# A change to a kernel

A Trainium2 kernel in raw Bass. Each change is traced through the code before it is run; then its result is given, and at the end why.

## The inputs

From the reference program:

~~~python
D_MODEL = 1024
BATCH = 1
SEQ = 512
DEPTH = 2
N_MIXERS = 2
N_A_LAYERS = (DEPTH + 1) // 2
N_B_LAYERS = DEPTH // 2
DIL_CONFIGS = ((128, 1), (512, 4), (2048, 16))
N_GROUPS = len(DIL_CONFIGS)
A_HEADS = 8
A_HEAD_DIM = 128
A_WIDTH = A_HEADS * A_HEAD_DIM
A_QKV_COLS = 3 * N_GROUPS * A_WIDTH
B_HEADS = 8
Q_LORA = 256
KV_LORA = 128
NOPE_DIM = 128
ROPE_DIM = 64
V_DIM = 128
QK_DIM = NOPE_DIM + ROPE_DIM
B_IN_COLS = Q_LORA + KV_LORA + ROPE_DIM
D_FF = 4 * D_MODEL
ROPE_THETA = 10000.0
EPS = 1e-6
Q_BLOCK = 128
NEG_FILL = -1e30
POOL_WINDOWS = (2, 4, 8, 16)
N_POOL_GROUPS = 4
POOL_GROUP_DIM = D_MODEL // 16
POOL_WIDTH = N_POOL_GROUPS * POOL_GROUP_DIM
HEAD_DIM = 64
N_Q_HEADS = D_MODEL // 128
N_KV_HEADS = 2
GROUP = N_Q_HEADS // N_KV_HEADS
Q_WIDTH = N_Q_HEADS * HEAD_DIM
KV_WIDTH = N_KV_HEADS * HEAD_DIM
WINDOW = 128
ROT_DIM = HEAD_DIM // 4
ROPE_THETA_2 = 500000.0
CONV_WIDTH = D_MODEL // 4
CONV_K = 3
N_BRANCHES = 3
FFN_K = 3
ALPHA = (2 * DEPTH) ** 0.25
def setup_inputs(seed=0):
    out = dict(first_inputs(seed))
    for name, value in second_inputs(seed + 1).items():
        if name != "x":
            out[name + "_2"] = value
    return out
def setup_inputs(seed=0):
    import zlib
    import numpy as np
    out = dict(_drawn_inputs(seed))
    spreads = {}
    factors = {'a_q_gain': 6.308,
     'a_k_gain': 5.762,
     'b_q_a_gain': 8.0,
     'b_kv_a_gain': 2.864,
     'b_q_gain': 8.0,
     'b_k_gain': 8.0,
     'pool_scale_2': 2.824,
     'attn_sinks_2': 59.568}
    for name, (base, spread) in spreads.items():
        noise = np.random.default_rng([zlib.crc32(name.encode()), seed]).standard_normal(out[name].shape)
        drawn = base * np.exp(spread * noise) if base else spread * noise
        out[name] = __import__('jax').numpy.asarray(drawn.astype(out[name].dtype))
    for name, factor in factors.items():
        out[name] = (out[name] * factor).astype(out[name].dtype)
    return out
~~~

## The kernel

This version passes the check below. Parts that the changes do not touch are left out, as marked.

~~~python
from contextlib import ExitStack, contextmanager
import numpy as np
import concourse.bass as bass
from concourse import mybir
F32 = mybir.dt.float32
F32R = mybir.dt.float32r
BF16 = mybir.dt.bfloat16
I32 = mybir.dt.int32
ALU = mybir.AluOpType
ACT = mybir.ActivationFunctionType
AX_X = mybir.AxisListType.X
P = 128
S = 512
D = 1024
KT = D // P
SLAB = 1024
# ... lines 17 to 20 left out
NSQ = 4
A_HEADS, A_GROUPS = 8, 3
# ... lines 23 to 25 left out
UP_SETS = D_FF2 // P // 2
DEPTH2 = 2
ALPHA = float((2 * 2) ** 0.25)
A_SCALE = 128.0 ** -0.5
B_SCALE = 192.0 ** -0.5
H_SCALE = 64.0 ** -0.5
# ... lines 32 to 42 left out
L_POOL, L_CONV, L_LN1G, L_LN1B, L_LN2G, L_LN2B, L_SINK = 0, 2, 8, 16, 24, 32, 40
L_TAPS = 48
N_LPAR = L_TAPS + 3 * 4 * UP_SETS
L_MIX = N_LPAR
N_LALL = N_LPAR + 2 * P
A_PAIR = dict(slab=18, group=6, sq=12, qk=12)
M_STEPS, M_PER = 32, 8
def m_round_at(pair):
    return max(M_PER * (pair - 1) - 1, 0)
def m_at(j, lag):
# ... lines 53 to 63 stand in the diff
    def __add__(self, k):
        return Pos(self.n + k, self.terms)
    def inside(self, per, i):
# ... lines 67 to 69 left out
    def value(self, k=0):
        v = self.n + k
        for per, i in self.terms:
            v = i * per + v
        return v
# ... lines 75 to 83 left out
        self.at = {name: Pos(0) for name in self.NAMES}
    def take(self, name, k=1):
        at = self.at[name]
        self.at[name] = at + k
        return at
# ... lines 89 to 117 left out
def add_waits(eng, sem, pos, k=0):
    if pos.terms or pos.n + k > 0:
        eng.wait_ge(sem, pos.value(k))
def block_program(nc, n_slabs, x_in, weights, consts, tables, masks_a, swaps_a, gains, table_h, layer_in, posn, out):
    with ExitStack() as ctx:
        def sb(name, shape, dt=F32):
            return ctx.enter_context(nc.sbuf_tensor(name, shape, dt))
        def sem(name):
            return ctx.enter_context(nc.semaphore(name))
        XT = sb("XT", [P, KT, S])
        HH = sb("HH", [P, KT, S], F32R)
        HL = sb("HL", [P, KT, S], F32R)
        MH = sb("MH", [P, KT, S], F32R)
        ML = sb("ML", [P, KT, S], F32R)
# ... lines 132 to 136 left out
        lpar = sb("lpar", [P, N_LALL])
# ... lines 138 to 140 left out
        arena = sb("arena", [P, 44 * S + 256])
        arena_r = nc.alloc_sbuf_tensor_at("arena_r", [P, 44 * S + 256], F32R, offset=arena_at)
        def tiles_r(at, n):
            return arena_r[:, at * S:(at + n) * S]
        def tiles(at, n=1):
            return arena[:, at * S:(at + n) * S]
        def tiles3(at, n):
            return tiles(at, n).rearrange("p (n s) -> p n s", s=S)
# ... lines 149 to 156 left out
        sq = tiles3(7, NSQ)
# ... lines 158 to 184 left out
        vM2 = tuple(tiles(at, 2).rearrange("p (t s) -> p t s", s=256) for at in (40, 9))
        rs_k = (tiles3(13, 2), tiles3(23, 20)[:, 0:20:19, :])
        smM, pTM = tuple(tiles(18 + n) for n in range(3)), tiles3(21, 2)
        XS = tiles3(26, 8)
        XS4 = XS.rearrange("p (n k) s -> p n k s", k=2)
# ... lines 190 to 200 stand in the diff
        mask_h = arena[:, 4 * S:4 * S + 256]
        posf = tiles(22)
# ... lines 203 to 205 left out
        wsum = arena[:, 8 * S:8 * S + 2 * UP].rearrange("p (n s) -> p n s", s=UP)
        pooled = tiles3(11, 2)
        mg = tiles3(5, 8)
        ycv = tiles3(5, 8)
        hfH = tiles3(13, NHF)
        xc, gb = tiles3(16, 2), tiles3(18, 2)
        sg = tiles3(16, 4)
# ... lines 213 to 218 stand in the diff
        kzH = tiles3(32, 2)
        vzH = tiles(34, 2).rearrange("p (h t s) -> p h t s", h=2, s=P)
        vtH = tiles(36)
        smH = tiles3(36, 3)
# ... lines 223 to 240 left out
        split_src, split_hi, split_done = sem("split_src"), sem("split_hi"), sem("split_done")
# ... lines 242 to 265 left out
        ln_var, x_final = sem("ln_var"), sem("x_final")
        ln_last, ln_sum, sq_half = sem("ln_last"), sem("ln_sum"), sem("sq_half")
        off_ready, centred = sem("off_ready"), sem("centred")
        rs_half, src_half, hi_half = sem("rs_half"), sem("src_half"), sem("hi_half")
        dve_held, pe_held = sem("dve_held"), sem("pe_held")
# ... lines 271 to 276 stand in the diff
            eng.sem_inc(sem, 1)
        def bank(g, n):
# ... lines 279 to 307 left out
        def tw_bank(g, n):
            return ps[:, 4 * g.mod(2) + n, :].rearrange("p (n t) -> p n t", t=256)
# ... lines 310 to 328 left out
        def _(sp):
# ... lines 330 to 355 left out
        def _(pool):
# ... lines 357 to 367 left out
        def _(act):
# ... lines 369 to 384 left out
            def high_parts(first, k, widths=(SLAB,)):
                for j in range(k):
                    w = widths[j % len(widths)]
                    high_part(first + j, w)
                    less_high_part(first + j, w)
            def set_of(nslab, between=None, at=0, done=0):
                g, s = c.take("group"), c.take("slab", nslab)
                if done:
                    high_parts(s + (SLOTS + done), nslab - done)
                elif between is not None:
                    high_parts(s + SLOTS, at)
                    between()
                    high_parts(s + (SLOTS + at), nslab - at)
                else:
                    high_parts(s + SLOTS, nslab)
                return g, s + (nslab - 1)
            def write_high(dst, src, s):
                act.wait_ge(split_src, s.value(1))
                act_f(dst, src, ACT.Copy).then_inc(split_hi, 1)
# ... lines 404 to 555 left out
            def a_pair(pair, before, second):
                q = c.take("qk", 12)
                if pair:
                    g0, last = a_finish(pair - 1, before)
# ... lines 560 to 562 left out
                g1, last = a_next(g0, n0, q)
                n1 = a_results(g1, 1, last, lambda: high_parts(last + SLOTS, 1))
                g2, last = a_next(g1, n1, q + 4)
                n2 = a_results(g2, 2, last, lambda: high_parts(last + SLOTS, 1))
                g, last = a_next(g2, n2, q + 8)
                wait_used(act, last)
                act_f(vA[:, :, :], ps[:, 4 * g.mod(2):4 * g.mod(2) + 4, :], ACT.Copy).then_inc(acc_free[g.mod(2)], FREE)
# ... lines 570 to 577 left out
                act_f(vB[64:P, 0:4, :], src[0:64], ACT.Copy)
                act_f(vB[0:64, 1:5, :], src[64:P], ACT.Copy).then_inc(ap_v, 1)
                high_parts(s + (SLOTS + 1), 1)
                return g
# ... lines 582 to 590 stand in the diff
                act.drain()
                act.wait_ge(split_done, sp.value(2 * i))
                act_f(hf2, tw_out, ACT.Square)
                act_f(MH[:, 2 * i:2 * i + 2, :], tw_out, ACT.Square).then_inc(split_hi, 2)
            def scaled_highs(last_up, layer):
# ... lines 596 to 598 left out
                act_f(HH[:, 1:KT:2, 256:S], XS[:, 1:KT:2, 256:S], ACT.Copy).then_inc(xs_hi, 1)
            def sum_high(n, layer):
                act.wait_ge(xs_sum, 4 * layer + n + 1)
                if n == 0:
                    dst = HH[:, 0:KT:2, 256:S]
                else:
# ... lines 605 to 611 stand in the diff
                        s = c.take("split", 4)
                        for t in range(4):
                            wait_taken(act, g, t + 1)
                            if t >= NHF:
                                act.wait_ge(split_done, (s + t).value(1 - NHF))
                            else:
                                add_waits(act, split_done, s, 0)
                            act_f(hf[:, t % NHF, :], relu[:, t % 2, :], ACT.Square)
                            act_f(MH[:, 4 * half + t, :], relu[:, t % 2, :], ACT.Square).then_inc(split_hi, 1)
# ... lines 621 to 624 left out
                    high_parts(s0 + 13, 3)
                def twist_quarter(q):
                    s, k, sp = c.take("slab", 8), k0 + 4 * (q - 1), c.take("split", 8)
# ... lines 628 to 634 stand in the diff
                        twist_square(k, i, sp)
                    high_parts(s + 12, 4)
                for q in range(4):
# ... lines 638 to 660 left out
            _, last = a_finish(A_HEADS // 2 - 1, before)
# ... lines 662 to 692 left out
            def m_gained(b, n, first, pair, gain):
                return act_f(m_in[pair % 2][:, first:first + n, :], ps[:, b:b + n, :], ACT.Identity,
                             scale=par[:, gain:gain + 1])
# ... lines 696 to 795 left out
            def closing(nslab, beta, end=False):
                g, s, gl = c.take("group"), c.take("slab", nslab) + SLOTS, c.take("group")
                n, ln = c.take("sq", KT), c.take("ln")
# ... lines 799 to 823 left out
                for k, at in enumerate(HALVES):
# ... lines 825 to 827 left out
                    act_f(rsH[:, at], rsH[:, at], ACT.Exp, scale=-0.5).then_inc(ts_ready if k else rs_half, 1)
                p = c.take("split", KT)
                if not end:
                    act.wait_ge(src_half, ln.value(1))
                    act_f(HH[:, 0, first], XT[:, 0, first], ACT.Identity, bias=lpar[:, beta:beta + 1])\
                        .then_inc(hi_half, 1)
                for t in range(KT):
                    act.wait_ge(split_src, (p + t).value(1))
                    bias = lpar[:, beta + t:beta + t + 1]
                    if t == 0 and not end:
                        act_f(HH[:, 0, second], XT[:, 0, second], ACT.Identity, bias=bias).then_inc(split_hi, 1)
                        less_high_part(s + (nslab - 2))
                        continue
                    if end:
                        act_f(XT[:, t, :], XT[:, t, :], ACT.Identity, bias=bias).then_inc(x_final, 1)
                        continue
                    act_f(HH[:, t, :], XT[:, t, :], ACT.Identity, bias=bias).then_inc(split_hi, 1)
                    if t in (1, 4, 6):
# ... lines 846 to 855 stand in the diff
                    for t in range(4):
                        tap = L_TAPS + 4 * (2 * UP_SETS + first + k) + t
                        act_f(ycv[:, yb + t, :], bank(g, t), ACT.Identity, scale=lpar[:, tap:tap + 1])\
                            .then_inc(y_ready, 1)
                    for t in range(2):
                        wait_taken(act, g, t + 1)
                        act_f(silu[:, t, :], ycv[:, yb + t, :], ACT.Silu).then_inc(silu_ready, 1)
                    for t in range(2):
                        write_high(MH[:, 2 * k + t, :], hfH[:, t, :], s + t)
# ... lines 865 to 871 stand in the diff
                g, last = set_of(4, done=2 if layer else 0)
                act.wait_ge(h_ready, hl.value(1))
                act.dma_start(lpar[:, :], layer_in[layer]).then_inc(layer_load, 16)
                wait_used(act, last)
                for dst, t in ((u[:, 0, 16:UP], 0), (u[:, 1, 16:UP], 1), (xc[:, 0, :], 2), (xc[:, 1, :], 3)):
                    act_f(dst, bank(g, t), ACT.Copy).then_inc(acc_free[g.mod(2)], 1)
                g, last = set_of(2)
                wait_used(act, last)
                act_f(qh[:, 4, :], bank(g, 0), ACT.Copy).then_inc(kq_ready, 1)
                act_f(vtH, bank(g, 1), ACT.Copy).then_inc(vt_ready, 1)
                gkv = g
                def values_out():
                    act.wait_ge(vt_turned, hl.value(1))
                    vps = bank(gkv, 2).rearrange("p (t s) -> p t s", s=P)
                    act_f(vzH[:, 0, :, 0:64], vps[:, :, 0:64], ACT.Copy).then_inc(acc_free[gkv.mod(2)], 1)
                    act_f(vzH[:, 1, :, 64:P], vps[:, :, 64:P], ACT.Copy).then_inc(acc_free[gkv.mod(2)], 2)
                g, last = set_of(4, values_out, 2)
                wait_used(act, last)
                for t in range(4):
                    act_f(qh[:, t, :], bank(g, t), ACT.Copy).then_inc(kq_ready, 1)
                g, last = set_of(4)
# ... lines 893 to 907 left out
                def exp_heads(j, a):
# ... lines 909 to 912 left out
                    for h in range(2):
                        op = act_f(smH[:, j % 3, h * w:(h + 1) * w], smH[:, j % 3, h * w:(h + 1) * w], ACT.Exp,
                                   scale=H_SCALE, bias=col[:, b + 16 + h:b + 17 + h],
# ... lines 916 to 975 left out
        def _(pe):
# ... lines 977 to 1002 left out
            def features(nslab, xh, xl, ready, first=0, n_tiles=4, width=512, per_slab=2, between=None, at=1, inside=None,
                         high_ready=None):
                n_k = nslab * per_slab
                def body(g, slot, k, kt):
                    if kt == 0 and high_ready is not None:
                        for n, at in enumerate(HALVES):
                            high_ready(n)
                            for t in range(n_tiles):
                                for w in (wh, wl):
                                    mm(bank(g, t)[:, at], w[:, slot, t * P:(t + 1) * P], xh[:, first, at],
                                       start=n == 0 and w is wh, stop=False, skip_group_check=True)
                        ready(0)
                        for t in range(n_tiles):
                            mm(bank(g, t), wh[:, slot, t * P:(t + 1) * P], xl[:, first, :], start=False, stop=False,
                               skip_group_check=True)
                        return None
                    ready(kt)
                    for t in range(n_tiles):
                        at = k * width + t * P
                        for w, x in ((wh, xh), (wh, xl), (wl, xh)):
                            op = mm(bank(g, t), w[:, slot, at:at + P], x[:, first + kt, :],
                                    start=(kt == 0 and w is wh and x is xh), stop=(kt == n_k - 1 and w is wl),
                                    skip_group_check=high_ready is not None)
                    return op
                return slab_set(nslab, per_slab, body, between, at, inside)
# ... lines 1028 to 1102 left out
            def a_output(g, pair, unit):
# ... lines 1104 to 1108 left out
                for _, half, layout, i, _, _ in steps:
                    for b in range(2):
# ... lines 1111 to 1115 left out
                        first, last = unit % 4 == half == b == 0, unit % 4 == 3 and half == b == 1
# ... lines 1117 to 1127 left out
            def a_pair(pair, ready, again, between, before):
# ... lines 1129 to 1133 left out
                g2 = features(4, HH, HL, nothing, inside=lambda kt: a_sums(g1, 3 * pair + 1, kt))
                tokens(4, 2, 512, lambda x, kt, t: x[:, kt, t:S:4], inside=lambda kt: a_sums(g2, 3 * pair + 2, kt))
                gs = c.take("group")
                a_scores(gs, pair, 0, q)
# ... lines 1138 to 1144 stand in the diff
                    x_hi, x_lo = right
                    w_hi_lo = left
                    for n, (w, x) in enumerate(((0, x_hi), (0, x_lo), (1, x_hi))):
                        op = mm(tw_bank(g, at // 2)[:, at % 2, :], w_hi_lo[w], x, start=opens and n == 0,
                                stop=closes and n == 2, skip_group_check=True)
                    return op
                for j in range(2):
                    slot = (s + j).mod(SLOTS)
                    wait_low(s + j)
                    for p in range(2):
                        n = 2 * j + p
                        opens, closes = n == 0, n == 3
                        def given(block):
                            at = 256 * block + P * p
                            return wh[:, slot, at:at + P], wl[:, slot, at:at + P]
                        def made(m):
                            return (t_hi[k % 2][:, m, j, P * p:P * p + P], t_lo[k % 2][:, m, j, P * p:P * p + P])
# ... lines 1162 to 1180 stand in the diff
                for q in range(4):
                    s = c.take("split", 8)
                    if q == 0:
                        features(4, HH, HL, split_ready(s1), between=norm_sum, at=2)
                        scale_read()
                        features(4, HH, HL, nothing)
                    else:
# ... lines 1188 to 1194 stand in the diff
            g = c.take("group")
            pe.wait_ge(warm_ready, 1)
            for _ in range(6):
                mm(bank(g, 3), warm[:, 0:P], warm, start=True, stop=True)
            s1, s2 = c.take("split", KT), c.take("split", KT)
# ... lines 1200 to 1222 left out
            s1 = c.take("split", KT)
# ... lines 1224 to 1235 left out
            s1 = c.take("split", 3)
# ... lines 1237 to 1359 left out
            def closing(nslab, xh, xl, end=False):
                g, s, gl = c.take("group"), c.take("slab", nslab), c.take("group")
                ln, n = c.take("ln"), c.take("sq", KT)
# ... lines 1363 to 1399 left out
                for k, b in enumerate((2, 0)):
                    pe.wait_ge(ln_sum, ln.times(2).value(k + 1))
# ... lines 1402 to 1412 left out
            def high_of(s, ln=None):
                def wait(half):
                    if half == 0 and ln is not None:
                        pe.wait_ge(hi_half, ln.value(1))
                    else:
                        pe.wait_ge(split_hi, s.value(1))
# ... lines 1419 to 1428 stand in the diff
            for layer in turns(c, DEPTH2, H_LAYER):
                hl = c.take("hl")
                entered = c.at["split"] + (-KT)
                features(4, HH, HL, split_ready(entered),
                         high_ready=high_of(entered, c.at["ln"] + (-1) if layer else None))
                def rotate(g, first, n):
                    for t in range(n):
                        pe.wait_ge(kq_ready, hl.times(5).value(first + t + 1))
                        mm(bank(g, t), rot_w, qh[:, (first + t + 4) % 5, :], start=True, stop=True).then_inc(rot_done, 1)
                def turn_values(g):
                    pe.wait_ge(vt_ready, hl.value(1))
# ... lines 1440 to 1485 left out
                def transpose(j):
                    if j > 0:
                        pe.wait_ge(att_c, (a + j).value(0))
                    pe.wait_ge(att_n, (a + j).value(1))
                    for b in range(blocks(j)):
                        op = nc.tensor.transpose(h_turned(gate, b * P, P), smH3[j % 3][:, b * P:(b + 1) * P], ident)
                    op.then_inc(att_t, 1)
# ... lines 1493 to 1505 left out
                done = gate_tiles(8, GATE_LEAD - 8)
                for i in range(H_STEPS + 3):
                    if i < H_STEPS:
                        score(i)
                    done = gate_tiles(done, gate_tiles_at(i))
# ... lines 1511 to 1529 left out
        def _(dve):
# ... lines 1531 to 1621 left out
            def residual(nslab, half, scale=None):
                g, s = c.take("group"), c.take("slab", nslab)
                dve.drain()
                wait_used(dve, s + (nslab - 1))
                for t in range(4):
                    x = XT[:, 4 * half + t, :]
                    if scale is None:
                        op = v.tensor_tensor(x, bank(g, t), x, ALU.add)
                    else:
                        op = v.scalar_tensor_tensor(out=x, in0=x, scalar=scale, in1=bank(g, t), op0=ALU.mult, op1=ALU.add)
                    op.then_inc(acc_free[g.mod(2)], 1)
# ... lines 1633 to 1743 left out
            def twist_raw(k, s):
                n = s.mod(SLOTS)
                for m in range(2):
                    dve.wait_ge(w_load[n + m], s.div(SLOTS).times(16).value(16))
                dve.drain()
                b12, b11, b21, b22 = (raw[:, n:n + 2, 256 * m:256 * m + 256] for m in range(4))
                v.tensor_tensor(t_raw[:, 0], b12, b11, ALU.subtract)
                v.tensor_tensor(t_raw[:, 1], b22, b12, ALU.subtract)
                dve.drain()
                v.tensor_tensor(t_raw[:, 2], b22, t_raw[:, 0], ALU.subtract)
                dve.drain()
                v.tensor_tensor(t_raw[:, 3], b21, t_raw[:, 2], ALU.subtract).then_inc(tw_raw, 1)
# ... lines 1756 to 1773 stand in the diff
                at = slice(2 * i, 2 * i + 2)
                v.tensor_tensor(ML[:, at, :], hf2, MH[:, at, :], ALU.subtract).then_inc(split_done, 2)
# ... lines 1776 to 1781 left out
            def input_sums(layer):
                x11, x21 = XS4[:, :, 0, 0:256], XS4[:, :, 0, 256:S]
                x12, x22 = XS4[:, :, 1, 0:256], XS4[:, :, 1, 256:S]
                s1, s2, s3, s4 = x_sum
                v.tensor_tensor(s1, x21, x22, ALU.add).then_inc(xs_sum, 1)
                dve.drain()
                v.tensor_tensor(s2, s1, x11, ALU.subtract).then_inc(xs_sum, 1)
                v.tensor_tensor(s3, x11, x21, ALU.subtract).then_inc(xs_sum, 1)
                dve.drain()
                v.tensor_tensor(s4, x12, s2, ALU.subtract).then_inc(xs_sum, 1)
# ... lines 1792 to 1797 left out
                v.tensor_tensor(HL[:, 0:KT:2, 256:S], s1, HH[:, 0:KT:2, 256:S], ALU.subtract).then_inc(xs_done, 1)
                for m, raw_sum in enumerate((s2, s3, s4)):
# ... lines 1800 to 1812 stand in the diff
                        if i == 1:
                            twist_low(k + 3)
                        twist_hidden(i, sp)
                def first_quarter():
                    for half in range(2):
                        g, last = skip_set(4)
# ... lines 1819 to 1822 left out
                        dve.sem_inc(split_src, 4)
                        wait_used(dve, last)
                        for t in range(5):
                            if t < 4:
                                if t >= 2:
                                    dve.wait_ge(split_hi, (s + t).value(-1))
# ... lines 1829 to 1872 left out
            g, last = skip_set(4)
# ... lines 1874 to 2011 left out
            def copy_low(s, first):
                for t in range(4):
                    dve.wait_ge(split_hi, (s + t).value(first + 1))
                    v.tensor_tensor(HL[:, first + t, :], XT[:, first + t, :], HH[:, first + t, :], ALU.subtract)\
                        .then_inc(split_done, 1)
            stream = c.at["split"] + 32
            ffn(lambda: copy_low(stream, 0), 1)
            c.take("split", KT)
            copy_low(stream, 4)
# ... lines 2021 to 2030 stand in the diff
                ln, ts, n = c.take("ln"), c.take("ts"), c.take("sq", KT)
                x = [XT[:, t, :] for t in range(KT)]
# ... lines 2033 to 2039 left out
                dve.wait_ge(ln_mean, ln.value(1))
                for t in range(4):
                    v.tensor_tensor(x[t], x[t], bank(gl, 0), ALU.subtract).then_inc(ln_x, 1)
# ... lines 2043 to 2101 left out
                dve.wait_ge(rs_half, ln.value(1))
                scaled(0, first).then_inc(src_half, 1)
                dve.wait_ge(ts_ready, ts.value(1))
                scaled(0, second).then_inc(split_src, 1)
                for t in range(KT):
                    if t + 1 < KT:
                        if end and t + 1 >= 4:
                            dve.wait_ge(centred, t + 1 - 3)
                        scaled(t + 1).then_inc(split_src, 1)
# ... lines 2111 to 2115 left out
                        low(t)
                    dve.drain()
                if end:
# ... lines 2119 to 2130 stand in the diff
                    yb = 4 * (k % 2)
                    def tap(w, t):
                        at = L_TAPS + 4 * (w * UP_SETS + first + k) + t
                        return lpar[:, at:at + 1]
                    for w in (1, 0):
                        for t in range(4):
                            if w:
                                dve.wait_ge(y_ready, n.times(4).value(t + 1))
                            y = ycv[:, yb + t, 2 - w:S]
                            op = v.scalar_tensor_tensor(out=y, in0=bank(g, t)[:, 0:S - 2 + w], scalar=tap(w, t), in1=y,
                                                        op0=ALU.mult, op1=ALU.add)
                            if not w:
                                op.then_inc(acc_free[g.mod(2)], 1)
                        dve.drain()
                    def make(t, tile):
# ... lines 2146 to 2151 stand in the diff
            for layer in turns(c, DEPTH2, H_LAYER):
                hl = c.take("hl")
                g0, _ = skip_set(4)
                gkv, _ = skip_set(2)
                gq, _ = skip_set(4)
                g1, _ = skip_set(4)
                gate, _ = skip_set(4)
                c.take("group")
# ... lines 2160 to 2165 stand in the diff
                    src, n_levels = u[:, t, :], 2 + 2 * t
                    for level in range(n_levels):
                        w = 1 << level
                        rows = slice(64, P) if level == n_levels - 1 else slice(0, P)
# ... lines 2170 to 2178 left out
                for n, t in enumerate((4, 0, 1, 2, 3)):
                    g = gq if t < 4 else gkv
                    dve.wait_ge(rot_done, hl.times(5).value(n + 1))
# ... lines 2182 to 2196 left out
                for w in (2, 1, 0):
                    for t in range(2):
                        tap = lpar[:, L_CONV + 2 * w + t:L_CONV + 2 * w + t + 1]
# ... lines 2200 to 2242 left out
                def low_part(j):
                    dve.wait_ge(att_h, (a + j).value(1))
                    h, lo = out_at(j)
                    v.tensor_tensor(lo, out_raw[:, (j % 4) * P:(j % 4 + 1) * P], h, ALU.subtract).then_inc(low_done, 1)
# ... lines 2247 to 2261 left out
                for half in range(2):
                    for b, k in enumerate((1, 2, 1)):
                        if half or b:
                            gg, _ = skip_set(4)
                        g, last = skip_set(k)
# ... lines 2267 to 2278 left out
                        for t in range(5):
# ... lines 2280 to 2282 left out
                            if t >= 1:
                                m = mg[:, half * 4 + t - 1, :]
                                op = v.tensor_tensor(m, m, sqH[:, t - 1, :], ALU.add)
                                if b == 2:
                                    op.then_inc(split_src, 1)
# ... lines 2288 to 2294 left out
                for first, sets in H_PARTS:
                    up_part(first, sets)
                closing(sets, None, L_LN2G, L_LN2B, layer == DEPTH2 - 1)
# ... lines 2298 to 2306 stand in the diff
    k, n = w.shape
    kt, per = k // P, SLAB // width
    w = w.reshape(kt // per if kt >= per else 1, min(kt, per), P, n // width, width)
    w = w.transpose(3, 0, 2, 1, 4).reshape(-1, P, min(kt, per) * width)
    out = np.zeros((w.shape[0], P, SLAB), w.dtype)
    out[:, :, :w.shape[2]] = w
    return out
def weight_stream(a):
    out = []
    w = a["a_w_qkv"][0].reshape(D, 3, A_GROUPS, A_HEADS, P)
    for pair in range(A_HEADS // 2):
# ... lines 2318 to 2333 left out
    for pair in range(B_HEADS // 2):
# ... lines 2335 to 2340 left out
    for layer in range(DEPTH2):
# ... lines 2342 to 2352 left out
        for half in range(2):
            at = slice(512 * half, 512 * half + 512)
            for b in range(3):
                out.append(slabs(gates[:, b, at], 512))
                out.append(slabs(branches[b][:, at], 512))
        out.append(slabs(a["w_o_2"][layer], 512))
# ... lines 2359 to 2365 stand in the diff
    f = np.float32
    c = np.zeros((P, N_CONST), f)
# ... lines 2368 to 2418 left out
    for layer in range(2):
# ... lines 2420 to 2432 left out
    for layer in range(DEPTH2):
# ... lines 2434 to 2439 left out
        for at, name in ((L_LN1G, "ln1_g_2"), (L_LN1B, "ln1_b_2"), (L_LN2G, "ln2_g_2"), (L_LN2B, "ln2_b_2")):
# ... lines 2441 to 2473 left out
~~~

## The check

Each version is built for the chip and then run in the instruction-level simulator with its race detector on. The run must end, and the outputs must be finite and agree with the reference within bounds. A version can fail by a data race, a semaphore race, a deadlock, NaN or inf, wrong values, a read of memory that it has not written, or a refusal by the build. The simulator fills memory that was never written with NaN and refuses most reads of bytes that still belong to an earlier tile.

## Change 1, to the kernel above

~~~diff
--- before.py
+++ after.py
@@ -53,11 +53,14 @@
     for pair in range(1, M_STEPS // M_PER):
         if j == m_round_at(pair) + lag:
             return pair
-H_PARTS = ((0, 3), (3, 4), (7, 4))
+H_PARTS = ((0, 3), (3, 2), (5, 2), (7, 4))
+H_TWIST = ((3, 2), (5, 2))
 H_STEPS = 16
 HALVES = (slice(0, 256), slice(256, 512))
 GATE_LEAD = 14
-H_LAYER = dict(slab=120, group=38, split=4 + 8 + 8 + 2 * UP_SETS + 8, att=16, hl=1, sq=16, ln=2, ts=2, up=UP_SETS)
+H_SUMS = sum(sets for _, sets in H_TWIST)
+H_LAYER = dict(slab=120, group=40 + H_SUMS, split=4 + 8 + 8 + 2 * UP_SETS + 8, att=16, hl=1, sq=16, ln=2, ts=2,
+               up=UP_SETS - H_SUMS, tw=2 * H_SUMS)
 class Pos:
     def __init__(self, n, terms=()):
         self.n, self.terms = n, tuple(terms)
@@ -190,11 +193,11 @@
         SH = tiles_r(34, 6).rearrange("p (m n t) -> p m n t", m=3, n=4)
         SL = tiles_r(5, 6).rearrange("p (m n t) -> p m n t", m=3, n=4)
         x_sum = [tiles(at, 2).rearrange("p (n t) -> p n t", n=4) for at in (40, 5, 7, 9)]
-        t_raw = tiles(14, 4).rearrange("p (m j c) -> p m j c", m=4, j=2)
+        t_raw = tiles(13, 4).rearrange("p (m j c) -> p m j c", m=4, j=2)
         t_hi, t_lo = (tuple(tiles_r(at + 8 * n, 4).rearrange("p (m j c) -> p m j c", m=4, j=2)
                             for n in range(2)) for at in (18, 22))
-        tw = arena[:, 40 * S:44 * S].rearrange("p (n t) -> p n t", t=256)
-        tw_out = arena[:, 40 * S:40 * S + 2 * S].rearrange("p (n s) -> p n s", s=S)
+        tw_ffn, tw_up = (tiles(at, 3).rearrange("p (n t) -> p n t", t=256) for at in (40, 9))
+        tw_out, up_out = tiles3(40, 2), tiles3(9, 2)
         hf2 = tiles3(11, 2)
         cosH, sinH = tiles(0), tiles(1)
         invc = tiles3(2, 2)
@@ -213,6 +216,12 @@
         silu = tiles3(16, 2)
         gc, cy = tiles3(20, 2), tiles3(22, 2)
         sqH = tiles3(20, 4)
+        up_y, up_silu, up_hf = tiles3(5, 2), tiles(7), tiles(8)
+        up_raw = [tiles(at, 2).rearrange("p (n t) -> p n t", t=S) for at in (26, 28, 30, 32)]
+        rest = arena_r[:, 12 * S:18 * S].rearrange("p (n t) -> p n t", t=S)[:, 0:6:5, :]
+        up_sums = [(MH[:, 6:8, :], ML[:, 6:8, :])] + [
+            tuple(tiles_r(at, 2).rearrange("p (n t) -> p n t", t=S) for at in pair) for pair in ((34, 36), (38, 40))] + [
+            (tiles_r(42, 2).rearrange("p (n t) -> p n t", t=S), rest)]
         CP = 2 + S
         cx = arena[:, 24 * S:24 * S + 2 * CP].rearrange("p (n s) -> p n s", s=CP)
         qh = tiles3(27, 5)
@@ -271,6 +280,8 @@
         xs_ready, xs_sum, xs_hi, xs_done = sem("xs_ready"), sem("xs_sum"), sem("xs_hi"), sem("xs_done")
         tw_raw, tw_hi, tw_low, tw_sum = sem("tw_raw"), sem("tw_hi"), sem("tw_low"), sem("tw_sum")
         tw_first, tw_copied = sem("tw_first"), sem("tw_copied")
+        up_sum, up_hi, up_done = sem("up_sum"), sem("up_hi"), sem("up_done")
+        up_tap, up_a, up_gate = sem("up_tap"), sem("up_a"), sem("up_gate")
         y_ready, silu_ready = sem("y_ready"), sem("silu_ready")
         block = ctx.enter_context(nc.Block())
         def held(eng, sem):
@@ -582,9 +593,9 @@
             def twist_high(k):
                 act.wait_ge(tw_raw, k + 1)
                 act_f(t_hi[k % 2], t_raw, ACT.Copy).then_inc(tw_hi, 1)
-            def twist_copy(k, g):
+            def twist_copy(k, g, tw):
                 act.wait_ge(tw_first, k + 1)
-                act_f(tw[:, 7], tw_bank(g, 0)[:, 0], ACT.Copy).then_inc(tw_copied, 1)
+                act_f(tw[:, 5], tw_bank(g, 0)[:, 0], ACT.Copy).then_inc(tw_copied, 1)
             def twist_square(k, i, sp):
                 act.wait_ge(tw_sum, k + i + 1)
                 act_f(tw_out, tw_out, ACT.Relu)
@@ -605,7 +616,7 @@
                     dst = SH[:, n - 1]
                 act_f(dst, x_sum[n], ACT.Copy).then_inc(xs_hi, 1)
             def ffn(between, layer):
-                s0, k0 = c.at["slab"], 12 * layer
+                s0, k0 = c.at["slab"], c.take("tw", 12).n
                 def first_quarter():
                     for half in range(2):
                         g, last = set_of(4, *((enter_scale, 3) if half == 0 else ()))
@@ -628,7 +639,7 @@
                     g = c.take("group", TWIST_SETS)
                     for i in range(TWIST_SETS):
                         high_parts(s + (4 + 2 * i), 1)
-                        twist_copy(k + i, g + i)
+                        twist_copy(k + i, g + i, tw_ffn)
                         high_parts(s + (5 + 2 * i), 1)
                         if i < 2:
                             twist_high(k + 2 + i)
@@ -846,10 +857,61 @@
                         high_part(s + (nslab - 1 + t // 3))
                     if t in (2, 5, 7):
                         less_high_part(s + (nslab - 1 + t // 3))
+            def up_sum_highs(n):
+                for m in range(4):
+                    act.wait_ge(up_sum, n + m + 1)
+                    act_f(up_sums[m][0], up_raw[m], ACT.Copy).then_inc(up_hi, 1)
+            def up_twisted(first, sets):
+                k, g, s, sp = c.take("tw", 2 * sets).n, c.take("group", 2 * sets), c.take("slab", 4 * sets), \
+                    c.take("split", 2 * sets)
+                high_parts(s + 4, 1)
+                twist_copy(k, g, tw_up)
+                high_parts(s + 5, 1)
+                for i in range(2 * sets):
+                    if i < 2 * sets - 2:
+                        twist_high(k + 2 + i)
+                    act.wait_ge(tw_sum, k + i + 1)
+                    for t in range(2):
+                        tap = L_TAPS + 4 * (2 * UP_SETS + first + i // 2) + 2 * t + i % 2
+                        act_f(up_y[:, t, :], up_out[:, t, :], ACT.Identity, scale=lpar[:, tap:tap + 1])\
+                            .then_inc(up_tap, 1)
+                    more = i + 1 < 2 * sets
+                    if more:
+                        high_parts(s + (6 + 2 * i), 1)
+                    act.wait_ge(up_a, k + i - 23)
+                    act_f(up_silu, up_y[:, 0, :], ACT.Silu).then_inc(up_gate, 1)
+                    if more:
+                        twist_copy(k + i + 1, g + (i + 1), tw_up)
+                    write_high(MH[:, i, :], up_hf, sp + i)
+                    if more:
+                        high_parts(s + (7 + 2 * i), 1)
+            def down_before_twist():
+                k = c.at["tw"].n
+                c.take("group")
+                n = c.take("slab", 2)
+                high_parts(n + 4, 2)
+                twist_high(k)
+                c.take("group")
+                n = c.take("slab", 2)
+                high_parts(n + 4, 1)
+                twist_high(k + 1)
+                high_parts(n + 5, 1)
             def up_part(first, sets):
+                if (first, sets) in H_TWIST:
+                    up_twisted(first, sets)
+                    if (first + sets, sets) in H_TWIST:
+                        down_before_twist()
+                    else:
+                        set_of(sets)
+                        set_of(sets)
+                    return
                 for k in range(sets):
                     n = c.take("up")
-                    g, last = set_of(4, done=0 if first or k else 2)
+                    if first == 0 and k == 2:
+                        at = 2 * (c.at["tw"].n - 24) // H_SUMS
+                        g, last = set_of(4, lambda: up_sum_highs(at), 3)
+                    else:
+                        g, last = set_of(4, done=0 if first or k else 2)
                     wait_used(act, last)
                     s = c.take("split", 2)
                     yb = 4 * (k % 2)
@@ -865,7 +927,14 @@
                 if first == H_PARTS[-1][0]:
                     log_and_exp()
                 set_of(sets)
-                if first != H_PARTS[-1][0]:
+                if first == 0:
+                    twist_high(c.at["tw"].n)
+                    c.take("group")
+                    s = c.take("slab", sets)
+                    high_parts(s + 4, 2)
+                    twist_high(c.at["tw"].n + 1)
+                    high_parts(s + 6, sets - 2)
+                elif first != H_PARTS[-1][0]:
                     set_of(sets)
             for layer in turns(c, DEPTH2, H_LAYER):
                 hl = c.take("hl")
@@ -1138,7 +1207,14 @@
                 g = tokens(2, 4, 256, lambda x, kt, t: x[:, kt, t * P:(t + 1) * P], lambda: a_scores(gs, pair, 1, q))
                 a_exchange(g, pair)
                 return g
-            def twist_set(k):
+            def ffn_sums(m, n):
+                if m == 0:
+                    return HH[:, 2 * n, 256:S], HL[:, 2 * n, 256:S]
+                return SH[:, m - 1, n, :], SL[:, m - 1, n, :]
+            def layer_sums(m, n):
+                at = slice(256 * (n % 2), 256 * (n % 2) + 256)
+                return tuple(x[:, n // 2, at] for x in up_sums[m])
+            def twist_set(k, sums):
                 g, s = c.take("group"), c.take("slab", 2)
                 wait_set_free(pe, g)
                 def product(at, left, right, opens, closes):
@@ -1162,19 +1238,17 @@
                         def plain(t, odd):
                             at = slice(256 * t, 256 * t + 256)
                             return HH[:, 2 * n + odd, at], HL[:, 2 * n + odd, at]
-                        def summed_x(m):
-                            return (SH[:, m, n, :], SL[:, m, n, :])
                         op = product(0, given(1), plain(0, 0), opens, closes)
                         if closes:
                             op.then_inc(tw_first, 1)
                         product(2, given(2), plain(0, 1), opens, False)
-                        product(7, given(3), summed_x(2), opens, False)
+                        product(7, given(3), sums(3, n), opens, False)
                         if n == 0:
                             pe.wait_ge(tw_low, k + 1)
                         product(6, made(3), plain(1, 1), False, closes)
-                        product(5, made(0), plain(1, 0), opens, False)
-                        product(3, made(2), summed_x(0), False, closes)
-                        op = product(4, made(1), summed_x(1), False, closes)
+                        product(5, made(0), sums(0, n), opens, False)
+                        product(3, made(2), sums(1, n), False, closes)
+                        op = product(4, made(1), sums(2, n), False, closes)
                     op.then_inc(w_used, 1)
             def ffn(layer):
                 s1 = c.take("split", KT)
@@ -1188,7 +1262,7 @@
                         if q == 1:
                             pe.wait_ge(xs_done, 5 * layer + 5)
                         for i in range(TWIST_SETS):
-                            twist_set(12 * layer + 4 * (q - 1) + i)
+                            twist_set(c.take("tw").n, ffn_sums)
                     features(4, MH, ML, split_ready(s))
                     features(4, MH, ML, nothing)
             pe.sem_inc(w_used, SLOTS)
@@ -1419,10 +1493,18 @@
                 return wait
             def up_part(first, sets, ready, high_ready=None):
                 s = c.at["split"]
-                for k in range(sets):
-                    features(4, HH, HL, ready, high_ready=None if k else high_ready)
-                    c.take("split", 2)
-                    c.take("up")
+                if (first, sets) in H_TWIST:
+                    at = c.at["tw"].n - 24
+                    if at % (2 * H_SUMS) == 0:
+                        pe.wait_ge(up_done, 4 * (at // (2 * H_SUMS)) + 4)
+                    for i in range(2 * sets):
+                        twist_set(c.take("tw").n, layer_sums)
+                    c.take("split", 2 * sets)
+                else:
+                    for k in range(sets):
+                        features(4, HH, HL, ready, high_ready=None if k else high_ready)
+                        c.take("split", 2)
+                        c.take("up")
                 features(sets, MH, ML, split_ready(s))
                 if first != H_PARTS[-1][0]:
                     features(sets, MH, ML, nothing)
@@ -1756,18 +1838,19 @@
             def twist_low(k):
                 dve.wait_ge(tw_hi, k + 1)
                 v.tensor_tensor(t_lo[k % 2], t_raw, t_hi[k % 2], ALU.subtract).then_inc(tw_low, 1)
-            def twist_sums(k):
+            def twist_sums(k, tw):
                 g, s = c.take("group"), c.take("slab", 2)
                 wait_used(dve, s + 1)
                 free = acc_free[g.mod(2)]
                 dve.wait_ge(tw_copied, k + 1)
-                v.tensor_tensor(tw[:, 0:5:4], tw[:, 7:8].broadcast_to((P, 2, 256)), tw_bank(g, 1), ALU.add)\
+                v.tensor_tensor(tw[:, 0:5:4], tw[:, 5:6].broadcast_to((P, 2, 256)), tw_bank(g, 1), ALU.add)\
                     .then_inc(free, 2)
                 dve.drain()
-                v.tensor_tensor(tw[:, 5:7], tw[:, 4:5].broadcast_to((P, 2, 256)), tw_bank(g, 2), ALU.add)
-                dve.drain()
-                v.tensor_tensor(tw[:, 1:3], tw[:, 5:7], tw_bank(g, 3), ALU.add).then_inc(free, 1)
-                v.tensor_tensor(tw[:, 3], tw[:, 5], tw_bank(g, 2)[:, 1], ALU.add).then_inc(free, 1)
+                v.tensor_tensor(tw[:, 1:3], tw[:, 4:5].broadcast_to((P, 2, 256)), tw_bank(g, 2), ALU.add)
+                dve.drain()
+                v.tensor_tensor(tw[:, 3], tw[:, 1], tw_bank(g, 2)[:, 1], ALU.add).then_inc(free, 1)
+                dve.drain()
+                v.tensor_tensor(tw[:, 1:3], tw[:, 1:3], tw_bank(g, 3), ALU.add).then_inc(free, 1)
                 dve.drain().then_inc(tw_sum, 1)
             def twist_hidden(i, sp):
                 dve.wait_ge(split_hi, sp.value(2 * i + 2))
@@ -1800,13 +1883,13 @@
                     dve.wait_ge(xs_hi, n + m + 3)
                     v.tensor_tensor(SL[:, m], raw_sum, SH[:, m], ALU.subtract).then_inc(xs_done, 1)
             def ffn(after_first, layer):
-                k0, s0 = 12 * layer, c.at["slab"]
+                k0, s0 = c.take("tw", 12).n, c.at["slab"]
                 def twist_quarter(q):
                     k, sp = k0 + 4 * (q - 1), c.take("split", 8)
                     s = c.at["slab"]
                     dve.sem_inc(split_src, 8)
                     for i in range(TWIST_SETS):
-                        twist_sums(k + i)
+                        twist_sums(k + i, tw_ffn)
                         if i == 0:
                             twist_low(k + 2)
                             twist_raw(k + 3, s + 6)
@@ -2021,10 +2104,6 @@
             dve.sem_inc(split_src, KT)
             dve.wait_ge(trig_ready, 1)
             v.tensor_scalar(cosH, cosH, cst[:, C_ISROT:C_ISROT + 1], cst[:, C_NOTROT:C_NOTROT + 1], ALU.mult, ALU.add)
-            v.memset(kzH[64:P, 0, :], 0.0)
-            v.memset(kzH[0:64, 1, :], 0.0)
-            v.memset(vzH[:, 0, :, 64:P], 0.0)
-            v.memset(vzH[:, 1, :, 0:64], 0.0)
             dve.drain().then_inc(h_ready, 1)
             def closing(nslab, scale, gamma, beta, end=False):
                 g, s, gl = c.take("group"), c.take("slab", nslab), c.take("group")
@@ -2119,12 +2198,67 @@
                     return
                 for t in range(KT):
                     bias = lpar[:, beta + t:beta + t + 1]
-                    if gamma == L_LN1G:
-                        op = v.tensor_scalar(x[t], x[t], bias, ALPHA, ALU.add, ALU.mult)
+                    v.tensor_scalar(x[t], x[t], bias, None, ALU.add).then_inc(x_final, 1)
+            def up_input_sums(n):
+                x11, x21, x12, x22 = (XT[:, odd:KT:2, at].rearrange("p (a b) t -> p a b t", b=2)
+                                      for odd in range(2) for at in HALVES)
+                s1, s2, s3, s4 = (x.rearrange("p a (b t) -> p a b t", b=2) for x in up_raw)
+                dve.drain()
+                v.tensor_tensor(s1, x21, x22, ALU.add).then_inc(up_sum, 1)
+                dve.drain()
+                v.tensor_tensor(s2, s1, x11, ALU.subtract).then_inc(up_sum, 1)
+                v.tensor_tensor(s3, x11, x21, ALU.subtract).then_inc(up_sum, 1)
+                dve.drain()
+                v.tensor_tensor(s4, x12, s2, ALU.subtract).then_inc(up_sum, 1)
+                for m in range(4):
+                    dve.wait_ge(up_hi, n + m + 1)
+                    v.tensor_tensor(up_sums[m][1], up_raw[m], up_sums[m][0], ALU.subtract).then_inc(up_done, 1)
+            def up_twisted(first, sets):
+                k, s, sp = c.take("tw", 2 * sets).n, c.at["slab"], c.take("split", 2 * sets)
+                def low_part(i):
+                    dve.wait_ge(split_hi, (sp + i).value(1))
+                    v.tensor_tensor(ML[:, i, :], up_hf, MH[:, i, :], ALU.subtract).then_inc(split_done, 1)
+                for i in range(2 * sets):
+                    twist_sums(k + i, tw_up)
+                    if i:
+                        low_part(i - 1)
+                    if i < 2 * sets - 2:
+                        twist_low(k + 2 + i)
+                    for t in range(2):
+                        dve.wait_ge(up_tap, 2 * (k + i - 24) + t + 1)
+                        for w in (1, 0):
+                            at = L_TAPS + 4 * (w * UP_SETS + first + i // 2) + 2 * t + i % 2
+                            y = up_y[:, t, 2 - w:S]
+                            if not w:
+                                dve.drain()
+                            v.scalar_tensor_tensor(out=y, in0=up_out[:, t, 0:S - 2 + w], scalar=lpar[:, at:at + 1], in1=y,
+                                                   op0=ALU.mult, op1=ALU.add)
+                        done = dve.drain()
+                        if t == 0:
+                            done.then_inc(up_a, 1)
+                    if i < 2 * sets - 3:
+                        twist_raw(k + 3 + i, s + (6 + 2 * i))
+                    dve.wait_ge(up_gate, k + i - 23)
+                    v.tensor_tensor(up_hf, up_silu, up_y[:, 1, :], ALU.mult).then_inc(split_src, 1)
+                low_part(2 * sets - 1)
+            def down_before_twist(sets, scale):
+                k, s = c.at["tw"].n, c.at["slab"] + 2 * sets
+                twist_raw(k, s)
+                residual(sets, 0, scale)
+                twist_low(k)
+                twist_raw(k + 1, s + 2)
+                twist_low(k + 1)
+                residual(sets, 1, scale)
+                twist_raw(k + 2, s + 4)
+            def up_part(first, sets):
+                if (first, sets) in H_TWIST:
+                    up_twisted(first, sets)
+                    if (first + sets, sets) in H_TWIST:
+                        down_before_twist(sets, None)
                     else:
-                        op = v.tensor_scalar(x[t], x[t], bias, None, ALU.add)
-                    op.then_inc(x_final, 1)
-            def up_part(first, sets):
+                        residual(sets, 0)
+                        residual(sets, 1)
+                    return
                 for k in range(sets):
                     n = c.take("up")
                     g, _ = skip_set(4)
@@ -2146,6 +2280,11 @@
                         dve.wait_ge(silu_ready, n.times(2).value(t + 1))
                         return v.tensor_tensor(tile, silu[:, t, :], ycv[:, yb + 2 + t, :], ALU.mult)
                     split(2, make, hfH, parts(MH, ML, 2 * k))
+                    if first == 0 and k == 1:
+                        up_input_sums(2 * (c.at["tw"].n - 24) // H_SUMS)
+                if first == 0:
+                    down_before_twist(sets, ALPHA)
+                    return
                 residual(sets, 0)
                 if first != H_PARTS[-1][0]:
                     residual(sets, 1)
@@ -2160,6 +2299,10 @@
                 for t in range(2):
                     v.memset(u[:, t, 0:16], 0.0)
                     v.memset(cx[:, t, 0:2], 0.0)
+                v.memset(kzH[64:P, 0, :], 0.0)
+                v.memset(kzH[0:64, 1, :], 0.0)
+                v.memset(vzH[:, 0, :, 64:P], 0.0)
+                v.memset(vzH[:, 1, :, 0:64], 0.0)
                 dve.drain()
                 for t in range(2):
                     wait_taken(dve, g0, t + 1)
@@ -2298,9 +2441,13 @@
                 dve.drain().then_inc(h_ready, 1)
 FFN_AT = (80, 164)
 TWIST_SETS = 4
-TWISTED = {at + 16 * q + j for at in FFN_AT for q in (1, 2, 3) for j in range(8)}
+H_AT = tuple(228 + 120 * layer + 54 for layer in range(2))
+FFN_TWISTED = [at + 16 * q + j for at in FFN_AT for q in (1, 2, 3) for j in range(8)]
+UP_TWISTED = [at + 4 * first + 2 * part[0] + j for at in H_AT for part in H_TWIST
+              for first in (part[0],) for j in range(4 * part[1])]
+TWISTED = set(FFN_TWISTED + UP_TWISTED)
 def twisted_slabs(w):
-    v = w.reshape(2, 2, 2, P, TWIST_SETS, 2, P)
+    v = w.reshape(2, 2, 2, P, w.shape[1] // (2 * P), 2, P)
     blocks = np.stack([v[:, :, k, :, :, f] for k, f in ((0, 1), (0, 0), (1, 0), (1, 1))])
     return np.ascontiguousarray(blocks.transpose(4, 1, 3, 0, 2, 5)).reshape(-1, P, SLAB)
 def slabs(w, width):
@@ -2359,7 +2506,12 @@
         up = a["w_up_2"][layer].reshape(D, 2, UP_SETS, 2 * P)
         for first, sets in H_PARTS:
             for k in range(first, first + sets):
-                out.append(slabs(up[:, :, k].reshape(D, 512), 512))
+                w = up[:, :, k].reshape(D, 2, 2, P)
+                if (first, sets) in H_TWIST:
+                    assert sum(len(n) for n in out) == H_AT[layer] + 4 * k + 2 * first
+                    out.append(twisted_slabs(w.transpose(0, 2, 1, 3).reshape(D, 512)))
+                else:
+                    out.append(slabs(w.reshape(D, 512), 512))
             out.append(slabs(a["w_down_2"][layer][2 * P * first:2 * P * (first + sets), :], 512))
     return np.concatenate(out, 0)
 def constants():
~~~

### Trace

1. The diff, hunk by hunk.
 - `H_PARTS` becomes (0,3),(3,2),(5,2),(7,4); `H_TWIST` holds the middle two; the `H_LAYER` counts change.
 - `t_raw` moves from tiles 14-17 to 13-16; `tw` shrinks to three tiles, at 40 (`tw_ffn`) or 9 (`tw_up`).
 - New views: `up_y` 5-6, `up_silu` 7, `up_hf` 8, `up_raw` 26-33, `up_sums` in MH/ML 6:8, tiles 34-43 and `rest`.
 - Six new semaphores.
 - ACT: `twist_copy` writes `tw[:,5]`; `up_sum_highs`, `up_twisted`, `down_before_twist` and new branches of `up_part`.
 - PE: `twist_set(k, sums)` and the twisted `up_part`.
 - DVE: `twist_sums` rewritten; the memsets of kzH/vzH move into the layer loop; ALPHA moves from the closing to `residual`; `up_input_sums` and `up_twisted` are added.
 - Host: `H_AT`, `UP_TWISTED`, and the up weights are permuted.

2. Does the new `twist_sums` keep the arithmetic? With c = `tw[5]`: tw0 = c + b1[0], tw4 = c + b1[1], then tw1:3 = tw4 + b2[0:2], tw3 = tw1 + b2[1], and last tw1:3 += b3. The old form gave tw3 = tw4 + b2[0] + b2[1] and the same tw1, tw2. Drains stand between each dependent pair. The frees are 2+1+1 = 4. Indices reach 5, and three tiles hold six 256-wide pieces. The sums are equal.

3. Slab and group counts. Per layer, seven plain sets take 7 groups and four twisted sets take 8, so 15 against 11; one more part adds two down groups. 38+4+2 = 44 = `40 + H_SUMS`. Slabs: a twisted set uses 2×2 = 4, the same as a plain one. The host assertion at k=3: 12 up slabs + 6 down slabs = 18 = 4·3+2·3. At k=5: 20+10 = 30. `UP_TWISTED` gives offsets 18..25 and 30..37. These agree.

4. Weight and tap layout. `reshape(D,2,2,P).transpose(0,2,1,3)` puts (block, a/gate) in the columns, so twisted set i holds block i%2 with t = 0 for a and t = 1 for gate. The tap index `2 * t + i % 2` reproduces the old bank order 0,1 | 2,3. The K tile is 4j+2p+k = 2n+k, matching `plain`. Closed.

5. `up_input_sums`: the generator yields (odd 0, half 0), (0,1), (1,0), (1,1) as x11, x21, x12, x22, the same naming as `input_sums`. s1 is drained before s2, and s2 before s4. The split a, (b t) puts n at tile n//2, column 256·(n%2), which is what `layer_sums` reads.

6. Semaphore values. For layer 0, `tw` = 24: at = 0, PE waits `up_done` ≥ 4. For layer 1, tw = 32: at = 8, PE waits 8, and `2 * 8 // 4` = 4 gives `up_sum` waits 5..8. `up_a` and `up_gate` wait k+i-23: 1 at k+i = 24, 9 at 32. `up_tap` waits 1,2 at i=0 and 15,16 at the last i of layer 0. All are reached.

7. The inner twisted loop. Can ACT overwrite `up_y` for i+1 while DVE still reads it for i? ACT waits `tw_sum` k+i+2, a DVE drain increment that follows the multiply. `up_hf` is reread by `low_part(i-1)` before the next multiply and after `split_hi`. `up_out` is rewritten by DVE only after its `up_tap` waits. `tw[5]` is rewritten after the `tw_sum` wait of the previous set. Each is held.

8. ALPHA. The closing now only adds the bias; with first == 0, `down_before_twist(sets, ALPHA)` calls `residual` for half 0 and half 1 with `x*ALPHA + bank`, so all eight tiles are scaled once. The later parts add unscaled. The input sums read XT before that scaling. Correct.

9. The lifetimes of `up_sums`. MH/ML 6:8: part 0 writes MH 0..5 only, the twisted parts 0..3, the last part 0..7 after the twists. Tiles 34-43 are not named by the printed up code. `rest` is `arena_r[:, 12*S:18*S]` with index 0:6:5, so indices 0 and 5: tiles 12 and 17. Its writer is `v.tensor_tensor(up_sums[m][1], up_raw[m], up_sums[m][0], ALU.subtract)` at m=3, called `if first == 0 and k == 1`.

10. Who else writes tiles 12 and 17 between that write and the PE reads? Part 0 still has k = 2 to run. Tile 12: `ycv` is 5-12 and `yb = 4 * (k % 2)` is 0 at k=2, so only tiles 5-8 are written; tile 12 survives. `tw_up` covers 9-11 and `t_raw` 13-16, so neither touches 12 or 17. Tile 17: `silu = tiles3(16, 2)` is tiles 16 and 17, and at k=2 ACT runs `act_f(silu[:, t, :], ycv[:, yb + t, :], ACT.Silu)` for t = 0 and 1. At t=1 it writes all 512 columns of tile 17.

11. Order of those two writes. ACT's k=2 set takes `up_sum_highs` as `between`, then waits `wait_taken(act, g, t + 1)`, which counts the `acc_free` increments DVE makes in k=2's w=0 taps. DVE issues those after `up_input_sums` and after a `dve.drain()`. So the low part is in tile 17 first and the Silu lands second, on every schedule. The order is by semaphores, so this is no race.

12. Is the low part rebuilt? `up_input_sums` runs once per layer, at k=1. Nothing printed writes `rest` again. PE then runs `product(7, given(3), sums(3, n), ...)`; for n = 2 and 3 `layer_sums` takes x[:, 1, ...], so `x_lo` is tile 17, holding silu of the second a-block of set 2. The term `(0, x_lo)` multiplies the high weights by it. A correct low part is only the rounding remainder of s4; this is a full activation. PE gets past `up_done`, which was already 4.

13. Extent. Product 7 lands in bank 3, half 1, which enters `tw[:, 2]`, the first 256 tokens of the gate output. It affects all eight twisted sets of each layer, in the gates of 4 of the 11 up sets. The values are finite: Silu of finite inputs, so no NaN. The bytes were written, so no unwritten read follows.

14. Other overlaps, briefly. `up_raw` 26-33 meets `t_hi[1]` and `t_lo[1]`, written only after later DVE work, and `up_raw` is read earlier. `t_raw` 13-16 meets `hfH` and silu tile 16 after k=2; DVE is their last reader, and drains before `twist_raw` writes. The memsets of kzH/vzH are now needed per layer because tiles 32-35 are reused, and they stand at the layer's start; the later lines that order PE are left out.

15. Weighing. Counts, waits, layouts and the rewritten sums hold. The certain fault is the low half of s4 in tile 17, replaced by Silu at k=2 in an ordered way before eight twisted sets read it. The forecast is a run that ends with finite, wrong outputs.

Verdict before the run: it gives wrong values (chance of passing: 12 in 100).

### Result

The version read memory that it had not written, or went out of bounds.

~~~text
RuntimeError: Attempt to read data for sbuf tensor arena_r_49 (id: 20) accessed memory that's potentially conflicting with
  - arena (line 127, 
~~~

## Trying a fix

Steps 9 to 12 found it: `rest` puts tile 17 in `arena_r`, the message's `arena_r_49`; `silu` rewrites it through `arena`, allocated by `sb` at line 127. The message is cut after that. Moving `silu` to tiles 15 and 16 leaves 17 to `rest`.

~~~diff
--- before.py
+++ after.py
@@ -214,5 +214,5 @@
         xc, gb = tiles3(16, 2), tiles3(18, 2)
         sg = tiles3(16, 4)
-        silu = tiles3(16, 2)
+        silu = tiles3(15, 2)
         gc, cy = tiles3(20, 2), tiles3(22, 2)
         sqH = tiles3(20, 4)
~~~

Set 2's Silu no longer touches tile 17, so the low part stays until PE reads it. Tiles 15 and 16 lie inside `t_raw`, which DVE fills only after its own last read of `silu`; the up part uses `hfH` only at 13 and 14. No count changes. Likely to pass; the risk is a left-out user of tile 15 or a hidden second fault. Chance of passing: 86 in 100.

The patched version passed the check.

The pass confirms that keeping `silu` off tile 17 ends the refusal, and that the rest of the change passes; the patched version was not run on a chip. It cures the fault and gives up nothing of the change. The forecast's "its own last read of `silu`" holds for sets 0 to 2: sets 7 to 10 use `silu` again, after the twisted sets have finished with `t_raw`.

## Why change 1 failed

The deciding rule comes from the check: most reads of bytes that still belong to another tensor are refused, and a write under `arena` gives them to `arena` even where `arena_r` covers the same range. Before the change, `silu` stood on the same tiles, but no `rest` had to outlive it. A chip has no tensor names: by the code it would multiply Silu values as the low part and give finite wrong gates in both layers (not run).

The trace in hindsight. Steps 9 to 12 reached the right bytes, writers and reader; the class is what failed. Step 13 closed with "The bytes were written, so no unwritten read follows", and step 15 forecast "a run that ends with finite, wrong outputs". Both took any write as enough and did not ask under which name it was made.

The stated check also refuses most reads of bytes that still belong to an earlier tile. The printed code shows two names over one range: `arena_r = nc.alloc_sbuf_tensor_at("arena_r", ...)` beside `arena`. `silu` comes from `tiles3`, hence `arena`; `rest` is cut from `arena_r`. Laid beside step 10's overlap, this gives a refusal at the first twisted set, before any output can be compared.

The patched version moves only `silu` and passes, so the one overlap was enough to explain the failure.

To carry over. When a change parks long-lived data in an arena seen through two tensor names, list every later write to those tiles until the last read, with the name of each; most reads of bytes last overwritten under the other name are refused, before wrong values can show, and bytes overwritten under the same name are read as wrong values.
